# A change to a kernel

A Trainium2 kernel in raw Bass. Each change is traced through the code before it is run; then its result is given, and at the end why.

## The inputs

From the reference program:

~~~python
D_MODEL = 1024
BATCH = 1
SEQ = 256
DEPTH = 1
N_MEM = 256
MEM_HEADS = 4
MEM_HEAD_DIM = 128
MEM_WIDTH = MEM_HEADS * MEM_HEAD_DIM
GDN_HEADS = 4
GDN_HEAD_DIM = 128
GDN_WIDTH = GDN_HEADS * GDN_HEAD_DIM
GDN_CONV = 4
GDN_CHUNK = 64
CONV_WIDTH = 512
SHORT_CONV = 3
N_BRANCH = 3
N_EXPERTS = 32
TOP_K = 4
D_FF_EXPERT = 1024
SWIGLU_LIMIT = 7.0
SWIGLU_ALPHA = 1.702
MOE_BLOCK = 256
LN_EPS = 1e-5
RMS_EPS = 1e-6
DEEPNORM_ALPHA = (2 * DEPTH) ** 0.25
DEEPNORM_BETA = (8 * DEPTH) ** -0.25
IN_SPLIT_SIZES = (3 * GDN_WIDTH, GDN_HEADS, GDN_HEADS, GDN_WIDTH,
                  CONV_WIDTH, CONV_WIDTH, CONV_WIDTH, MEM_WIDTH, N_BRANCH * D_MODEL)
D_IN_PROJ = 3 * GDN_WIDTH + 2 * GDN_HEADS + GDN_WIDTH + 3 * CONV_WIDTH + MEM_WIDTH + N_BRANCH * D_MODEL
kernel_name = 'hybrid_gdn_shortconv_memxattn_moe_deepnorm'
_drawn_inputs = setup_inputs
def setup_inputs(seed: int = 0) -> dict:
    key = jax.random.key(seed)
    ks = jax.random.split(key, 24)
    f32 = jnp.float32
    L = DEPTH
    def nrm(k, shape, scale):
        return jax.random.normal(k, shape, f32) * scale
    dt = jnp.exp(jax.random.uniform(ks[7], (L, GDN_HEADS), f32, float(np.log(1e-3)), float(np.log(1e-1))))
    return {
        'x': nrm(ks[0], (BATCH, SEQ, D_MODEL), 1.0),
        'mem': nrm(ks[1], (BATCH, N_MEM, D_MODEL), 1.0),
        'ln0_g': 1.0 + nrm(ks[2], (D_MODEL,), 0.02),
        'ln0_b': nrm(ks[3], (D_MODEL,), 0.02),
        'w_in': nrm(ks[4], (L, D_MODEL, D_IN_PROJ), D_MODEL ** -0.5),
        'conv_qkv': nrm(ks[5], (L, GDN_CONV, 3 * GDN_WIDTH), GDN_CONV ** -0.5),
        'conv_mix': nrm(ks[6], (L, SHORT_CONV, CONV_WIDTH), SHORT_CONV ** -0.5),
        'a_log': jnp.log(jax.random.uniform(ks[8], (L, GDN_HEADS), f32, 1.0, 16.0)),
        'dt_bias': dt + jnp.log(-jnp.expm1(-dt)),
        'gdn_norm': 1.0 + nrm(ks[9], (L, GDN_HEAD_DIM), 0.02),
        'w_mem_kv': nrm(ks[10], (L, D_MODEL, 2 * MEM_WIDTH), D_MODEL ** -0.5),
        'w_br': nrm(ks[11], (L, N_BRANCH, GDN_WIDTH, D_MODEL), GDN_WIDTH ** -0.5),
        'w_o': nrm(ks[12], (L, D_MODEL, D_MODEL), DEEPNORM_BETA * D_MODEL ** -0.5),
        'ln1_g': 1.0 + nrm(ks[13], (L, D_MODEL), 0.02),
        'ln1_b': nrm(ks[14], (L, D_MODEL), 0.02),
        'w_router': nrm(ks[15], (L, D_MODEL, N_EXPERTS), D_MODEL ** -0.5),
        'b_router': nrm(ks[16], (L, N_EXPERTS), 0.01),
        'w_gate_up': nrm(ks[17], (L, N_EXPERTS, D_MODEL, 2 * D_FF_EXPERT), D_MODEL ** -0.5),
        'b_gate_up': nrm(ks[18], (L, N_EXPERTS, 2 * D_FF_EXPERT), 0.01),
        'w_down': nrm(ks[19], (L, N_EXPERTS, D_FF_EXPERT, D_MODEL), DEEPNORM_BETA * D_FF_EXPERT ** -0.5),
        'b_down': nrm(ks[20], (L, N_EXPERTS, D_MODEL), 0.01),
        'ln2_g': 1.0 + nrm(ks[21], (L, D_MODEL), 0.02),
        'ln2_b': nrm(ks[22], (L, D_MODEL), 0.02),
    }
def setup_inputs(seed=0):
    import zlib
    import numpy as np
    out = dict(_drawn_inputs(seed))
    spreads = {}
    factors = {'gdn_norm': 4.293,
     'b_router': 2.933,
     'b_gate_up': 8.0,
     'b_down': 8.0,
     'ln2_g': 2.751,
     'ln2_b': 2.828}
    for name, (base, spread) in spreads.items():
        noise = np.random.default_rng([zlib.crc32(name.encode()), seed]).standard_normal(out[name].shape)
        drawn = base * np.exp(spread * noise) if base else spread * noise
        out[name] = __import__('jax').numpy.asarray(drawn.astype(out[name].dtype))
    for name, factor in factors.items():
        out[name] = (out[name] * factor).astype(out[name].dtype)
    return out
~~~

## The kernel

This version passes the check below. Parts that the changes do not touch are left out, as marked.

~~~python
from contextlib import ExitStack
import concourse.bass as bass
from concourse import mybir
F32 = mybir.dt.float32
F32R = mybir.dt.float32r
I32 = mybir.dt.int32
U32 = mybir.dt.uint32
BF16 = mybir.dt.bfloat16
ALU = mybir.AluOpType
ACT = mybir.ActivationFunctionType
AX = mybir.AxisListType
P = 128
D = 1024
T = 256
NT = T // P
KD = D // P
H = 4
DH = 128
W = H * DH
# ... lines 20 to 22 left out
LEVELS = 6
NE = 32
TOPK = 4
FF = 1024
CAP = 64
EXTRA = T * TOPK // CAP
ITEMS = NE + EXTRA + 1
SLOT = 4096
RAW = 3
PIECE = SLOT // 4
SPLITS = 3
EC = 6
RING = 10
ROUND = 5
ROUNDS = (NE - 2) // ROUND
TABLES = NE - 10
assert ROUND * EC % RING == 0 and ROUNDS * ROUND == NE - 2
# ... lines 40 to 50 left out
MIXER_SLOTS = (
# ... lines 52 to 54 left out
    + [s for b in (2, 1, 0) for s in (("in", C_GL + D * b), ("in", C_GL + D * b + W), ("br", b))]
    + [("wo", 0), ("wo", W)]
)
N_MIX = len(MIXER_SLOTS)
GDN_STEPS = (
    ["scalars", "decay", "norms", "lengths", "scores", "tokens"]
    + ["lx0"] + [f"{half}{n}" for n in range(1, LEVELS) for half in ("lx", "xlx")]
# ... lines 62 to 65 left out
def mixer_schedule():
    order = [("memT", n) for n in range(3)] + [("prep", 0), ("memT", 3), ("prep", 1), ("prep", 2), ("ln", 0, 0)]
    order += [("km", 0), ("ln", 0, 1), ("km", 1), ("km", 2), ("km", 3)]
    order += [("hT", t, j) for t in range(NT) for j in range(2)] + [("ab", 0), ("abT", 0), ("log decay",)]
    order += [("vm", n) for n in range(NT)]
    order += [("g", "scalars"), ("qkv", 0), ("qkv", 1), ("g", "decay"), ("qkv", 2)]
    order += [("qkv", n) for n in range(3, 12)]
    g = [s for s in GDN_STEPS if s not in ("scalars", "decay", "olen", "onorm")]
    long = [(kind, n) for kind in ("z", "xc", "gc", "gb", "qm") for n in range(4)]
    order += [long.pop(0) for _ in range(2)]
    for unit in long:
        order += [unit]
        if unit not in (("xc", 0), ("xc", 2)):
            order += [("g", g.pop(0))]
        if unit[0] == "qm":
            order += [("score", unit[1])] + ([("soft", unit[1] - 1)] if unit[1] else [])
    order += [("soft", H - 1)]
    attention = [("pT", 0), ("pT", 1), ("ym", 0), ("pT", 2), ("ym", 1), ("pT", 3), ("ym", 2), ("ym", 3)]
    for n in range(KD):
        order += [("gate", 2, n)]
        order += [attention.pop(0)]
        order += [("g", s) for s in g[:2 if len(g) > KD - n else 1]]
        g = g[2 if len(g) > KD - n else 1:]
    assert not g and not attention
    for b in (2, 1, 0):
        order += [("gate", b, n) for n in range(KD)] if b < 2 else []
        for n in range(KD):
            order += [("br", b, n)]
            if b == 0:
                order += [("sum hi", n)] + ([("sum", n - 1)] if n else [])
            if b == 2:
                order += {0: [("g", "olen")], 3: [("g", "onorm")]}.get(n, [])
# ... lines 98 to 104 stand in the diff
    out, q = [], 0
    uses = {}
    for s in order:
        n = {"km": 1, "qkv": 1, "z": 1, "xc": 1, "gc": 1, "gb": 1, "qm": 1, "gate": 1}.get(s[0], 0)
        if s[0] == "br":
            n = s[2] % 2
            uses[s] = [q]
        if s[0] in ("vm", "wo"):
            n = 4 * (s[-1] == 0)
        if n:
            uses[s] = list(range(q, q + n))
            out += [("prep", m + SPLITS) for m in uses[s] if m + SPLITS < 4 * N_MIX]
            q += n
        out.append(s)
    assert q == 4 * N_MIX
    return out, uses
SCHEDULE, PIECES_OF = mixer_schedule()
NOT_UNITS = ("g", "prep", "ln", "ya", "sum hi", "sum", "soft", "log decay")
UNITS = [s for s in SCHEDULE if s[0] not in NOT_UNITS]
BANKS = 3
def hybrid_layer(nc, x, mem, ln0_g, ln0_b, w_in, conv_qkv, conv_mix, a_log, dt_bias, gdn_norm,
                 w_mem_kv, w_br, w_o, ln1_g, ln1_b, w_router, b_router, w_gate_up, b_gate_up,
                 w_down, b_down, ln2_g, ln2_b, out):
    with ExitStack() as ctx:
        def sb(name, shape, dt=F32, scope=ctx):
            return scope.enter_context(nc.sbuf_tensor(name, shape, dt))
        def sem(name):
            return ctx.enter_context(nc.semaphore(name))
        ROW_MIX = 4 * 3 * H
        ROW_NORM = ROW_MIX + 3 * H
        ROW_G = ROW_NORM + 1
        ROW_B, N_ROWS = ROW_G + KD, ROW_G + 2 * KD
        ps = [ctx.enter_context(nc.psum_tensor(f"bank{n}", [P, 512], F32)) for n in range(8)]
        class Space:
            def __init__(self, tensor, size):
                self.tensor, self.size, self.used = tensor, size, 0
            def at(self, start, *shape):
                n = 1
                for k in shape:
                    n *= k
                assert start + n <= self.size, (start + n, self.size)
                a = self.tensor[:, start:start + n]
                if len(shape) == 2:
                    a = a.rearrange("p (a b) -> p a b", b=shape[1])
                return a
            def new(self, *shape):
                a, n = self.at(self.used, *shape), 1
                for k in shape:
                    n *= k
                self.used += n
# ... lines 155 to 179 stand in the diff
        pre_g, beta = tiny.new(NT, H), tiny.new(NT, H)
        t_a, t_b, t_c = tiny.new(NT, H), tiny.new(NT, H), tiny.new(NT, H)
# ... lines 182 to 192 stand in the diff
        o_pad = e.used; e.new(3 * R)
        squares = e.at(o_pad, 2 * H, T)
        T1, LTs = e.at(o_pad, NPB, P), [e.at(o_pad + R, NPB, P), e.at(o_pad + 2 * R, NPB, P)]
        nkcT, o_tok = e.at(o_pad, H, T), e.at(o_pad + R, NT, W)
        o_qkv = e.used; qkvT = e.new(12, T)
        blocks = e.at(o_qkv, LEVELS + 1, P)
        qT, kT, vT = qkvT[:, 0:H, :], qkvT[:, H:2 * H, :], qkvT[:, 2 * H:3 * H, :]
        kbe, vbeta = e.at(o_qkv + R, NPB, P), e.at(o_qkv + 2 * R, NPB, P)
        o_eb = e.used; expg = e.new(NPB, P)
        state, vnew = e.at(o_eb, H, DH), e.at(o_eb + W, H, DH)
# ... lines 203 to 205 left out
        assert e.used >= 4 * SLOT
        vm = e.new(NT, W)
        decayT_o = e.used; decayT = e.new(NPB, P)
        yaT = e.at(decayT_o, H, T)
        o_gb = e.used; gb, xc = e.new(H, T), e.new(H, T)
        first_gates = e.at(o_gb, KD, T)
        upad_o = e.used; upad = e.new(H, T + 2)
        pT = e.at(upad_o, H, T)
        DEAD = e.used
        o_x = e.used; X, XT = e.new(NPB, P), e.new(NPB, P)
        lnp0 = e.at(o_x, 2, D)
        merged = e.at(o_x, KD, T)
        o_mem = e.used; mem_tok = e.new(NT, D)
        probs = e.at(o_mem, H, 2 * T).rearrange("p h (t m) -> p h t m", t=NT)
        gates = e.at(o_mem, KD, T)
# ... lines 221 to 236 stand in the diff
        up1, gate1 = l.new(512), l.new(512)
        h_tok = gate1
        slot_iota, part_iota, e_iota = l.new(P), l.new(P), l.new(NE)
# ... lines 240 to 266 stand in the diff
        lnp2 = RING_SLOTS[LN2_SLOT][:, 0:2 * D].rearrange("p (a b) -> p a b", a=2)
        x_in, mem_in = sem("x_in"), sem("mem_in")
        rows_in, ab_in, adt_in = sem("rows_in"), sem("ab_in"), sem("adt_in")
        lnp_in = [sem(f"lnp{n}_in") for n in range(3)]
        router_in, ebias_in = sem("router_in"), sem("ebias_in")
        piece_in = [sem(f"piece_in{n}") for n in range(4)]
# ... lines 273 to 278 stand in the diff
        bank_full = [sem(f"bank_full{n}") for n in range(BANKS)]
        bank_free = [sem(f"bank_free{n}") for n in range(BANKS)]
        bank_hi = sem("bank_hi")
        x1_added = sem("x1_added")
        consts, pads = sem("consts"), sem("pads")
        cols_turned, cols_ready = sem("cols_turned"), sem("cols_ready")
        pool_chain, dve_chain, act_chain = sem("pool_chain"), sem("dve_chain"), sem("act_chain")
        ln_var, ln_root, ln_done = sem("ln_var"), sem("ln_root"), sem("ln_done")
        silu_done = sem("silu_done")
        g_pe, g_dve, g_act, g_pool = sem("g_pe"), sem("g_dve"), sem("g_act"), sem("g_pool")
        ab_split, ab_act, ab_dve = sem("ab_split"), sem("ab_act"), sem("ab_dve")
        g_dve_scal, g_dve_sq = sem("g_dve_scal"), sem("g_dve_sq")
        att_max, att_p = sem("att_max"), sem("att_p")
        gated = sem("gated")
        yb_ready, yb_hi, yb_split = sem("yb_ready"), sem("yb_hi"), sem("yb_split")
        ya_ready, ya_hi, ya_split = sem("ya_ready"), sem("ya_hi"), sem("ya_split")
        sum_ready, sum_hi = sem("sum_ready"), sem("sum_hi")
        r_max, r_exp, r_mask, r_sel, r_cols, r_items, r_turned = (sem(n) for n in (
            "r_max", "r_exp", "r_mask", "r_sel", "r_cols", "r_items", "r_turned"))
        moe_consts = sem("moe_consts")
        onehots, gathered, tokens_in = sem("onehots"), sem("gathered"), sem("tokens_in")
        rows_copied, x_turned, tokens_cut = sem("rows_copied"), sem("x_turned"), sem("tokens_cut")
        chunks_used = sem("chunks_used")
        gu_done, gate_cut, sig_done, hid_done = sem("gu_done"), sem("gate_cut"), sem("sig_done"), sem("hid_done")
        gate_done, gate_sig, up_cut = sem("gate_done"), sem("gate_sig"), sem("up_cut")
        hid_turned, hid_copied = sem("hid_turned"), sem("hid_copied")
        down_done, y_copied = sem("down_done"), sem("y_copied")
        sc_turned, sc_copied, half_done = sem("sc_turned"), sem("sc_copied"), sem("half_done")
        half_out, out_stored = sem("half_out"), sem("out_stored")
# ... lines 308 to 313 left out
        for u in UNITS:
            for q in PIECES_OF.get(u, []):
# ... lines 316 to 318 left out
                else:
                    v = u[:-1] + (1,) if u[0] in ("vm", "wo") else u
                    piece_end[q] = (bank_full[bank_of(v)], turn_of(v))
        LO_ENGINE = ["dve" if q < 2 else "pool" if q % 2 == 0 or MIXER_SLOTS[q // 4][0] == "br" else "dve" for q in range(4 * N_MIX)]
# ... lines 323 to 326 left out
        def piece_views(q):
            n, j = q // 4, q % 4
            kind = MIXER_SLOTS[n][0]
            flat, hi, lo = raw[n % RAW], w_hi[:, q % SPLITS, :], w_lo[:, q % SPLITS, :]
            if kind == "br":
                k, src = H, flat.rearrange("p (k n) -> p k n", k=H)[:, :, 2 * P * j:2 * P * (j + 1)]
            elif MIXER_SLOTS[n] == ("kv", W) or kind == "wo":
                k, src = 2, flat.rearrange("p (k n) -> p k n", k=KD)[:, 2 * j:2 * j + 2, :]
            else:
                k, src = KD, flat.rearrange("p (k n) -> p k n", k=KD)[:, :, P * j:P * (j + 1)]
            return src, hi.rearrange("p (k n) -> p k n", k=k), lo.rearrange("p (k n) -> p k n", k=k)
# ... lines 338 to 391 left out
        def pe_gdn(pe, name):
# ... lines 393 to 399 left out
            if name == "scalars":
                pe.wait_ge(g_dve_scal, 1)
                pe.wait_ge(consts, 3)
                mm(ps[3][:, 0:NPB], block_upper[:], g_log, start=True, stop=True)
                ins = mm(ps[3][:, NPB:2 * NPB], block_ones[:], g_log, start=True, stop=True)
            elif name == "decay":
                pe.wait_ge(g_dve, GD["scalars"])
                for p in range(NPB):
                    mm(out4(p), spread(g_log, p // H, p % H), block_upper[:], start=True, stop=True)
# ... lines 409 to 446 left out
            elif name.startswith("xlx"):
# ... lines 448 to 451 left out
                if n < LEVELS - 1:
                    for p in range(NPB):
                        ins = mm(out4(NPB + p), XT[:, p, :], T1[:, p, :], start=True, stop=True)
            elif name == "kcum":
                pe.wait_ge(g_dve, GD[f"xlx{LEVELS - 1}"])
# ... lines 457 to 492 left out
        def dve_gdn(v, name, step):
# ... lines 494 to 502 left out
            elif name == "decay":
                v.wait_ge(g_pe, GP[name])
                for p in range(NPB):
                    d.scalar_tensor_tensor(out=decayT[:, p, :], in0=ps[4 + p // 4][:, (p % 4) * P:(p % 4 + 1) * P],
                                           scalar=gcum[:, p // H, p % H:p % H + 1], in1=negmask[:],
# ... lines 508 to 560 left out
            elif name.startswith("xlx"):
                v.wait_ge(g_pe, GP[name])
                last = int(name[3:]) == LEVELS - 1
# ... lines 564 to 615 left out
        def prep_lo(eng, ops, q, who):
            if lo_engine(q) == who:
                src, hi, lo = piece_views(q)
                eng.wait_ge(split_hi, q + 1)
                ops.tensor_tensor(lo, src, as_f32(hi), ALU.subtract).then_inc(split_lo[who], 1)
        def slot_dma(sp, n):
            kind, c = MIXER_SLOTS[n]
            dst = raw[n % RAW]
            if kind == "br":
                dst, src = dst.rearrange("p (k n) -> p k n", k=H), w_br[0, c].rearrange("(k p) n -> p k n", p=P)
            else:
                m = {"kv": w_mem_kv, "in": w_in, "wo": w_o}[kind][0]
                dst = dst.rearrange("p (k n) -> p k n", k=KD)
                src = m.rearrange("(k p) n -> p k n", p=P)[:, :, c:c + W]
            if n >= RAW:
                raw_spent(sp, n - RAW)
            if n == 0:
                for j in range(4):
                    sp.dma_start(dst[:, :, j * P:(j + 1) * P], src[:, :, j * P:(j + 1) * P]).then_inc(piece_in[j], 16)
            else:
                sp.dma_start(dst, src).then_inc(raw_in[n % RAW], 16)
        def raw_spent(sp, n):
            for who in split_lo:
                sp.wait_ge(split_lo[who], lo_count(4 * n + 3, who))
        def chunk_dma(sp, c, gu, dn, dst, landed):
            if c < 4:
                src = gu[4 * P * (c // 2):4 * P * (c // 2 + 1), :].rearrange("(p k) n -> p (k n)", k=4)
                src = src[:, SLOT * (c % 2):SLOT * (c % 2 + 1)]
            else:
                src = dn[4 * P * (c - 4):4 * P * (c - 3), :].rearrange("(p k) n -> p (k n)", k=4)
# ... lines 646 to 660 stand in the diff
        def further_places(i):
            return [(slot, landed, 16 * i + (count - 16 * (NE - 1))) for slot, landed, count in item_places(NE - 1)]
        def chunk_spent(eng, m, items=0):
            i, c = items + m // EC, m % EC
            if c == 3:
                eng.wait_ge(gu_done, i + 1)
            elif c == 5:
                eng.wait_ge(down_done, i + 1)
            else:
                eng.wait_ge(chunks_used, 4 * i + (c + 1 if c < 3 else 4))
        PAIRED_FROM = (2 + ROUND) * EC
# ... lines 672 to 674 left out
        def _(sp):
            def bcast(dst, src, done):
                sp.dma_start(dst, src).then_inc(done, 16)
# ... lines 678 to 680 left out
            bcast(lnp0[:, 0, :], ln0_g.rearrange("(a d) -> a d", a=1).broadcast_to([P, D]), lnp_in[0])
            bcast(lnp0[:, 1, :], ln0_b.rearrange("(a d) -> a d", a=1).broadcast_to([P, D]), lnp_in[0])
            rows = small_rows
# ... lines 684 to 687 left out
            sp.dma_start(rows[ROW_B:N_ROWS, :], ln1_b[0].rearrange("(c p) -> c p", p=P)).then_inc(rows_in, 16)
            sp.dma_start(w_ab, w_in[0].rearrange("(k p) n -> p k n", p=P)[:, :, C_AB:C_AB + 2 * H]).then_inc(ab_in, 16)
            sp.dma_start(adt[:, 0, :], a_log.broadcast_to([P, H])).then_inc(adt_in, 16)
            sp.dma_start(adt[:, 1, :], dt_bias.broadcast_to([P, H])).then_inc(adt_in, 16)
            sp.dma_start(wr[:], w_router[0].rearrange("(k p) e -> p k e", p=P)).then_inc(router_in, 16)
            sp.dma_start(br_bc[:], b_router.broadcast_to([P, NE])).then_inc(router_in, 16)
            for n in range(1, N_MIX):
                slot_dma(sp, n)
                if n in EARLY_CHUNKS:
                    sp.wait_ge(ya_ready, 1)
                    c = EARLY_CHUNKS[n]
                    chunk_dma(sp, c, w_gate_up[0, 0], w_down[0, 0], *ring_place(c)[0:2])
            sp.wait_ge(ya_split, 1)
            sp.wait_ge(yb_split, 1)
# ... lines 702 to 708 stand in the diff
                                 m[0, 4 * P * c:4 * P * (c + 1)].rearrange("(p k) -> p k", k=4)).then_inc(lnp_in[1], 16)
            for c in range(RAW):
                raw_spent(sp, N_MIX - RAW + (c - N_MIX) % RAW)
                chunk_dma(sp, c, w_gate_up[0, 0], w_down[0, 0], *ring_place(c)[0:2])
            sp.wait_ge(bank_full[bank_of(("wo", 1, 1))], turn_of(("wo", 1, 1)))
# ... lines 714 to 727 stand in the diff
                    gu = w_gate_up[0, bass.ds(ex, 1), :, :].rearrange("e d f -> (e d) f")
# ... lines 729 to 739 stand in the diff
            bcast(lnp2[:, 1, :], ln2_b.broadcast_to([P, D]), lnp_in[2])
            sp.wait_ge(r_items, 1)
            n_items = sp.value_load(count_i[0:1, 0:1], min_val=NE, max_val=NE + EXTRA)
            with sp.If_ne(sp.to_reg(n_items), NE):
                with sp.Fori(NE, n_items) as i:
                    ex = sp.value_load(ids_i[0:1, bass.ds(i, 1)], min_val=0, max_val=NE - 1)
                    gu = w_gate_up[0, bass.ds(ex, 1), :, :].rearrange("e d f -> (e d) f")
                    dn = w_down[0, bass.ds(ex, 1), :, :].rearrange("e d f -> (e d) f")
                    for c in range(EC):
                        chunk_spent(sp, c, i - 1)
# ... lines 750 to 757 left out
        def _(pool):
# ... lines 759 to 765 left out
            eng.affine_select(out=ident[:], in_=ones[:], pattern=[[-1, P]], compare_op=ALU.is_equal,
                              fill=0.0, base=0, channel_multiplier=1).then_inc(consts, 1)
# ... lines 768 to 770 left out
            def masks():
                eng.affine_select(out=before[:], in_=ones[:], pattern=[[1, P]], compare_op=ALU.is_gt,
                                  fill=0.0, base=0, channel_multiplier=-1)
                for n in range(LEVELS + 1):
# ... lines 775 to 777 left out
                    step(eng.affine_select(out=v, in_=o, pattern=[[-s, P // s], [0, s]],
                                           compare_op=ALU.is_ge, fill=0.0, base=0, channel_multiplier=1))
                    step(eng.affine_select(out=v, in_=v, pattern=[[s, P // s], [0, s]],
                                           compare_op=ALU.is_ge, fill=0.0, base=s - 1, channel_multiplier=-1))
                eng.tensor_scalar(alpha_ident[:], ident[:], ALPHA, None, ALU.mult)
                step(eng.tensor_copy(block_ones[:], blocks[:, LEVELS, :]))
                step(eng.affine_select(out=block_upper[:], in_=block_ones[:], pattern=[[1, P]],
                                       compare_op=ALU.is_ge, fill=0.0, base=0, channel_multiplier=-1))
                step(eng.tensor_scalar(negmask[:], block_upper[:], -1.0, BIG, ALU.add, ALU.mult))
                for n in range(LEVELS):
                    step(eng.tensor_tensor(level_mask[:, n, :], blocks[:, n + 1, :], blocks[:, n, :], ALU.subtract))
                for n in range(LEVELS):
                    ins = eng.affine_select(out=level_mask[:, n, :], in_=level_mask[:, n, :], pattern=[[1, P]],
                                            compare_op=ALU.is_gt, fill=0.0, base=0, channel_multiplier=-1)
# ... lines 792 to 794 left out
            MASK_LEVEL.update({("g", f"lx{n - 1}"): n for n in range(1, LEVELS)})
            for s in SCHEDULE:
                if s[0] == "prep":
                    prep_lo(pool, eng, s[1], "pool")
                if s in MASK_LEVEL:
# ... lines 800 to 806 left out
                    m = level_mask[:, n:n + 1, :].broadcast_to([P, NPB, P])
                    eng.tensor_tensor(LTs[n % 2], LT, m, ALU.mult).then_inc(g_pool, 1)
            wait_sums(pool, KD)
# ... lines 810 to 822 left out
        def _(act):
# ... lines 824 to 839 left out
            for s in SCHEDULE:
                kind = s[0]
                if kind in ("memT", "hT", "km", "vm", "z", "xc", "gb", "qm", "gate", "pT", "ym", "x1T"):
                    act.wait_ge(bank_full[bank_of(s)], turn_of(s))
                free = bank_free[bank_of(s)] if kind not in NOT_UNITS else None
                if kind == "prep":
# ... lines 846 to 849 left out
                    else:
                        act.wait_ge(raw_in[n % RAW], 16 * len(range(n % RAW or RAW, n + 1, RAW)))
# ... lines 852 to 854 left out
                    src, hi, _ = piece_views(q)
                    a.copy(hi, src).then_inc(split_hi, 1)
# ... lines 857 to 862 left out
                elif kind == "ln":
# ... lines 864 to 873 left out
                elif kind == "abT":
                    act.wait_ge(ab_dve, 1)
                    step(a.activation(t_b, t_b, ACT.Exp))
                    step(a.activation(ea, adt[:, 0, :], ACT.Exp))
# ... lines 878 to 891 left out
                elif kind == "score":
                    act.wait_ge(att_max, s[1] + 1)
                    for t in range(NT):
                        ins = a.activation(probs[:, s[1], t, :], ps[bank_of(s)][:, t * T:(t + 1) * T], ACT.Exp,
                                           bias=s_neg[:, s[1], t:t + 1], scale=DH ** -0.5,
                                           accum_out=s_sum[:, s[1], t:t + 1])
# ... lines 898 to 914 left out
                elif kind == "ya":
                    act.wait_ge(ya_ready, 1)
                    act.wait_ge(bank_full[bank_of(("br", 2, KD - 1))], turn_of(("br", 2, KD - 1)))
# ... lines 918 to 929 left out
                elif kind == "logits" and s[1] == 1:
                    for t in range(NT):
                        act.wait_ge(r_max, t + 1)
                        a.activation(el[:, t, :], logits[:, t, :], ACT.Exp, bias=r_neg[:, t:t + 1])
                        a.activation(top_e[:, t, 0:TOPK], top_v[:, t, 0:TOPK], ACT.Exp,
                                     bias=r_neg[:, t:t + 1], accum_out=r_sum[:, t:t + 1]).then_inc(r_exp, 1)
# ... lines 936 to 940 left out
            def item(i):
                copy_rows(i + 1)
                act.wait_ge(gate_cut, i + 1)
                a.activation(sig1, gate1, ACT.Sigmoid, scale=SWIGLU_ALPHA).then_inc(sig_done, 1)
                act.wait_ge(hid_turned, i + 1)
                a.copy(hidT.rearrange("p a b -> p (a b)"), ps[3][:, :]).then_inc(hid_copied, 1)
                act.wait_ge(down_done, i + 1)
                a.copy(y_tok[0:64, :], ps[3][0:64, :]).then_inc(y_copied, 1)
# ... lines 949 to 959 left out
        def _(pe):
            mm = nc.tensor.matmul
            tr = nc.tensor.transpose
            def piece(q):
                pe.wait_ge(split_lo[lo_engine(q)], lo_count(q))
                _, hi, lo = piece_views(q)
# ... lines 966 to 976 left out
            def project_rows(s, lhs_hi, lhs_lo, sums=False, apart=False):
                both = [s, s[:-1] + (1,)]
                order = [(j, t) for j in range(4) for t in range(NT)]
                if apart:
                    order = order[:4] + [(j, t) for t in range(NT) for j in (2, 3)]
                for j, t in order:
# ... lines 983 to 988 left out
                    for kk in range(2):
                        k = 2 * j + kk
                        ins = three(ps[bank_of(u)][:, :], lhs_hi[:, k, t * P:(t + 1) * P], lhs_lo[:, k, t * P:(t + 1) * P],
                                    hi[:, kk, :], lo[:, kk, :], k == 0, k == KD - 1)
                    if k == KD - 1:
# ... lines 994 to 996 left out
            def residual(t, half):
                for k in range(4 * half, 4 * half + 4):
                    ins = mm(ps[4 + 2 * t + half][:, (k % 4) * P:(k % 4 + 1) * P], x1T[:, k, t * P:(t + 1) * P],
                             alpha_ident[:], start=(k % 4 == 0), stop=True, skip_group_check=True)
                ins.then_inc(x1_added, 1)
            def keep_warm(n, bk):
                for _ in range(n):
                    mm(bk[:, 0:P], ident[:], ident[:], start=True, stop=True)
            pe.wait_ge(consts, 1)
            for s in SCHEDULE:
# ... lines 1007 to 1013 left out
                if kind not in ("vm", "wo") and unit_at[s] >= BANKS:
# ... lines 1015 to 1030 left out
                elif kind in ("hT", "x1T"):
                    t, j = s[1:]
                    if s == ("x1T", 1, 0):
# ... lines 1034 to 1038 left out
                elif kind == "ab":
                    pe.wait_ge(rows_in, 80)
                    tr(ps[3][:, 0:N_ROWS], small_rows[:, :], ident[0:N_ROWS, 0:N_ROWS]).then_inc(cols_turned, 1)
                    wait_copied(pe, "hT", 4)
                    pe.wait_ge(ab_split, 2)
                    for k in range(KD):
                        ins = three(bk[0:2 * H, 0:T], w_ab_hi[:, k, :], w_ab_lo[:, k, :], act_hi[:, k, :], act_lo[:, k, :],
                                    k == 0, k == KD - 1)
# ... lines 1047 to 1082 left out
                elif kind == "wo":
                    if s[2] == 0:
                        project_rows(s, act_hi, act_lo, s[1] == 0, s[1] == 1)
                elif kind == "logits":
                    t = s[1]
                    wait_copied(pe, "x1T", 2 * t + 2)
                    pe.wait_ge(router_in, 32)
                    for k in range(KD):
                        ins = mm(bk[:, 0:NE], x1T[:, k, t * P:(t + 1) * P], wr[:, k, :], start=(k == 0), stop=(k == KD - 1))
                    ins.then_inc(bank_full[b], 1)
                elif kind == "rank":
# ... lines 1094 to 1096 left out
                    mm(bk[:, 0:NE], before[:], mask[:, 0, :], start=True, stop=True)
                    mm(bk[:, NE:2 * NE], ones[:], mask[:, 0, :], start=True, stop=False)
                    mm(bk[:, NE:2 * NE], before[:], mask[:, 1, :], start=False, stop=True)
                    for t in range(NT):
                        ins = mm(bk[0:NE, 2 * NE:2 * NE + 1], mask[:, t, :], ones[:, 0:1], start=(t == 0), stop=(t == 1))
# ... lines 1102 to 1113 left out
            def bias():
                for c in range(2):
                    for n in range(2):
                        rows = slice(NE * (2 * n + c), NE * (2 * n + c + 1))
                        mm(ps[1 + n][64 * c:64 * c + 64, :], e_row[rows, :], bgu[rows, :], start=True, stop=False)
            def gate_up(i, places, first=False, tables=False):
                pe.wait_ge(tokens_in, i + 1)
                bias()
                for q in range(4):
# ... lines 1123 to 1125 left out
                    for at, bk in ((0, ps[1]), (FF, ps[2])):
                        for kk in range(2):
                            k = 2 * q + kk
                            for c in range(2):
                                ins = mm(bk[64 * c:64 * c + 64, :], x_slotT[:, k % 4, 64 * (k // 4):64 * (k // 4) + 64],
                                         w[:, kk, at + 512 * c:at + 512 * (c + 1)], start=False, stop=(k == KD - 1))
                        if q == 3 and at == 0:
# ... lines 1133 to 1136 left out
                    if q == 1:
                        pe.wait_ge(onehots, i + 2)
# ... lines 1139 to 1158 left out
                    for c in range(2):
                        r = 2 * t + c
                        ins = mm(ps[3][NE * r:NE * (r + 1), P:2 * P], weights[:, t, 0:NE], ident[:], start=True, stop=True)
                ins.then_inc(r_cols, 1)
            def further_ranks():
                pe.wait_ge(r_sel, 1)
                for t in range(NT):
                    o = ps[3][:, t * EXTRA:(t + 1) * EXTRA]
                    mm(o, rankT[0:NE, t * P:(t + 1) * P], sel[0:NE, :], start=True, stop=False)
                    mm(o, ones[0:NE, :], selb[0:NE, :], start=False, stop=True)
                for t in range(NT):
# ... lines 1170 to 1175 stand in the diff
                        ins = mm(ps[4 + 2 * t + c][:, :], weightT4[rows, :], bdown[rows, :],
                                 start=False, stop=True, skip_group_check=True)
                ins.then_inc(r_cols, 1)
            def turn_hidden(i):
                pe.wait_ge(hid_done, i + 1)
                for c in range(4):
                    ins = tr(ps[3][:, c * P:(c + 1) * P], h_tok[:, c:4 * P:4], ident[:])
                ins.then_inc(hid_turned, 1)
            def down(i, places):
                pe.wait_ge(hid_copied, i + 1)
                for q in range(2):
# ... lines 1187 to 1189 left out
                    for kk in range(4):
                        for c in range(2):
                            ins = mm(ps[3][64 * c:64 * c + 64, :], hidT[:, kk, 64 * q:64 * q + 64],
# ... lines 1193 to 1200 left out
            def scatter_tile(t, done=None):
                for c in range(2):
                    ins = mm(ps[4 + 2 * t + c][:, :], scatter[64 * c:64 * c + 64, t * P:(t + 1) * P],
                             y_tok[64 * c:64 * c + 64, :], start=False, stop=True, skip_group_check=True)
                    if done is not None:
                        ins.then_inc(done, 1)
            def scatter_add(i):
                pe.wait_ge(sc_copied, i + 1)
                for t in range(NT):
                    scatter_tile(t)
            residual(1, 0)
            residual(1, 1)
            pe.wait_ge(bank_free[bank_of(("rank", 0))], turn_of(("rank", 0)))
            pe.wait_ge(onehots, 1)
            gather()
# ... lines 1216 to 1222 stand in the diff
            down(0, item_places(0))
            def item(i, places, tables=False):
                gate_up(i, places, tables=tables)
                scatter_add(i - 1)
                turn_hidden(i)
                turn_tokens(i + 1)
                down(i, places)
            for i in range(1, 2 * ROUND + 1):
                item(i, item_places(i))
            with pe.Fori(2, ROUNDS - 2) as j:
                for u in range(ROUND):
                    item(ROUND * j + (1 + u), item_places(2 * ROUND + 1 + u, j - 2))
            for i in range(ROUND * (ROUNDS - 2) + 1, NE - 1):
                item(i, item_places(i), tables=(i == TABLES))
            pe.wait_ge(r_items, 1)
            n_items = pe.value_load(count_i[0:1, 0:1], min_val=NE, max_val=NE + EXTRA)
# ... lines 1239 to 1249 left out
        def _(v):
# ... lines 1251 to 1258 left out
            def variance(t):
                d.bn_aggr(ln_mv[:, t, :], tiny.at(12 * t, 12)).then_inc(ln_var, 1)
# ... lines 1261 to 1274 left out
            def top_four(t):
                step(d.max(top_v[:, t, :], logits[:, t, :]))
                step(d.max_index(top_i[:, t, :], top_v[:, t, :], logits[:, t, :]))
                d.tensor_scalar(r_neg[:, t:t + 1], top_v[:, t, 0:1], -1.0, None, ALU.mult).then_inc(r_max, 1)
                step(d.tensor_copy(top_f[:, t, :], top_i[:, t, :]))
                step(d.tensor_scalar(mask[:, t, :], e_iota, top_f[:, t, 0:1], None, ALU.is_equal))
                for k in range(1, TOPK):
                    ins = d.scalar_tensor_tensor(out=mask[:, t, :], in0=e_iota, scalar=top_f[:, t, k:k + 1],
                                                 in1=mask[:, t, :], op0=ALU.is_equal, op1=ALU.add)
# ... lines 1284 to 1287 left out
            for s in SCHEDULE:
# ... lines 1289 to 1295 left out
                if kind == "ln":
                    n, t = s[1:]
                    if n == 0:
# ... lines 1299 to 1305 left out
                        if t == 1:
                            v.wait_ge(ab_in, 16)
                            step(d.tensor_copy(w_ab_hi[:], w_ab))
                            d.tensor_tensor(w_ab_lo[:], w_ab, as_f32(w_ab_hi[:]), ALU.subtract).then_inc(ab_split, 2)
# ... lines 1310 to 1324 left out
                if kind == "soft":
                    h = s[1]
                    v.wait_ge(bank_free[bank_of(("score", h))], turn_of(("score", h)))
                    step(d.reciprocal(s_rec[:, h, :], s_sum[:, h, :]))
                    for t in range(NT):
                        ins = d.tensor_scalar(probs[:, h, t, :], probs[:, h, t, :], s_rec[:, h, t:t + 1], None, ALU.mult)
                    ins.then_inc(att_p, 1)
                    continue
                if kind == "sum":
# ... lines 1334 to 1339 left out
                if kind == "sum hi":
# ... lines 1341 to 1345 left out
                if kind in ("memT", "hT", "ym"):
                    hi_parts += 1
                    v.wait_ge(bank_hi, hi_parts)
                    if kind == "memT":
                        hi, lo = (p[:, 2 * s[1]:2 * s[1] + 2, :] for p in (src_hi, src_lo))
                        src = bk[:, :].rearrange("p (a b) -> p a b", a=2)
                    elif kind == "hT":
                        t, j = s[1:]
                        hi, lo = (p[:, 4 * j:4 * j + 4, t * P:(t + 1) * P] for p in (act_hi, act_lo))
                        src = bk[:, :].rearrange("p (a b) -> p a b", b=P)
                    else:
                        hi, lo = (p[:, s[1], :] for p in (src_hi, src_lo))
                        src = bk[:, 0:T]
                    d.tensor_tensor(lo, src, as_f32(hi), ALU.subtract).then_inc(free, 1)
# ... lines 1360 to 1374 left out
                elif kind == "ab":
                    v.wait_ge(cols_turned, 1)
                    d.tensor_copy(small_cols[:], ps[3][:, 0:N_ROWS]).then_inc(cols_ready, 1)
# ... lines 1378 to 1380 left out
                elif kind == "abT":
# ... lines 1382 to 1384 left out
                    for t in range(NT):
                        step(d.tensor_tensor(pre_g[:, t, :], ab[:, t, 0:H], adt[:, 1, :], ALU.add))
# ... lines 1387 to 1413 left out
                elif kind == "score":
# ... lines 1415 to 1417 left out
                    d.tensor_scalar(s_neg[:, h, :], s_max[:, h, :], -DH ** -0.5, None, ALU.mult).then_inc(att_max, 1)
                elif kind == "br":
# ... lines 1420 to 1425 left out
                    else:
                        gt = gates[:, c, :]
                        d.tensor_tensor(bk[:, 0:T], bk[:, 0:T], gt, ALU.mult).then_inc(gated, 1)
                        v.wait_ge(gated, KD * (1 - b) + c + 1)
# ... lines 1430 to 1450 left out
                elif kind == "logits":
# ... lines 1452 to 1456 left out
                    d.tensor_tensor(logits[:, t, :], bk[:, 0:NE], br_bc[:], ALU.add).then_inc(free, 1)
# ... lines 1458 to 1477 left out
            def one_hots(i):
                for t in range(NT):
                    ins = d.tensor_scalar(onehot[:, t, :], slot_iota[:, 0:CAP], ranks[:, t, bass.ds(i, 1)], None, ALU.is_equal)
                ins.then_inc(onehots, 1)
# ... lines 1482 to 1495 left out
            def hidden(i):
# ... lines 1497 to 1499 left out
                d.tensor_tensor(gate1, gate1, sig1, ALU.mult).then_inc(gate_sig, 1)
# ... lines 1501 to 1505 left out
            def copy_y(i):
                v.wait_ge(down_done, i + 1)
                d.tensor_copy(y_tok[64:128, :], ps[3][64:128, :]).then_inc(y_copied, 1)
            def copy_scatter(i):
                v.wait_ge(sc_turned, i + 1)
                d.tensor_copy(scatter, ps[3][:, 0:T]).then_inc(sc_copied, 1)
# ... lines 1512 to 1535 left out
            def further_items():
                v.wait_ge(r_cols, 1)
                step(d.tensor_copy(rankT[0:NE, :], ps[3][0:NE, 0:T]))
                d.tensor_copy(weightT[0:NE, :], ps[3][0:NE, T:2 * T]).then_inc(r_turned, 1)
# ... lines 1540 to 1561 left out
            d.tensor_copy(scatter, ps[0][:, 0:T]).then_inc(sc_copied, 1)
            v.wait_ge(lnp_in[2], 32)
            for t in range(NT):
# ... lines 1565 to 1568 left out
                d.bn_aggr(ln_mv[:, t, :], tiny.at(12 * t, 12)).then_inc(ln_var, 1)
# ... lines 1570 to 1600 left out
~~~

## The check

Each version is built for the chip and then run in the instruction-level simulator with its race detector on. The run must end, and the outputs must be finite and agree with the reference within bounds. A version can fail by a data race, a semaphore race, a deadlock, NaN or inf, wrong values, a read of memory that it has not written, or a refusal by the build. The simulator fills memory that was never written with NaN and refuses most reads of bytes that still belong to an earlier tile.

## Change 1, to the kernel above

~~~diff
--- before.py
+++ after.py
@@ -98,7 +98,7 @@
         order += [("sum", KD - 1)] if b == 0 else []
         order += [("ya", 0)] if b == 2 else []
     order += [("wo", 0, t) for t in range(NT)]
-    order += [("wo", 1, 0), ("ln", 1, 0), ("wo", 1, 1), ("x1T", 0, 0), ("ln", 1, 1), ("x1T", 0, 1)]
+    order += [("wo", 1, 0), ("ln", 1, 0), ("wo", 1, 1), ("ln", 1, 1), ("x1T", 0, 0), ("x1T", 0, 1)]
     order += [("x1T", 1, 0), ("x1T", 1, 1), ("logits", 0), ("logits", 1)]
     order += [("rank", 0)]
     assert SPLITS == 3
@@ -155,25 +155,14 @@
                 return a
         hx = sb("hx", [P, NT, D])
         raw01 = sb("raw", [P, 2, SLOT])
-        wr = sb("wr", [P, KD, NE])
-        br_bc = sb("br_bc", [P, NE])
         ident = sb("ident", [P, P])
         ones = sb("ones", [P, P])
-        block_upper = sb("block_upper", [P, P])
-        block_ones = sb("block_ones", [P, P])
-        negmask = sb("negmask", [P, P])
-        alpha_ident = sb("alpha_ident", [P, P])
         before = sb("before", [P, P])
-        level_mask = sb("level_mask", [P, LEVELS, P], BF16)
-        small_rows = sb("small_rows", [N_ROWS, P])
         small_cols = sb("small_cols", [P, N_ROWS])
-        w_ab_hi = sb("w_ab_hi", [P, KD, 2 * H], F32R)
-        w_ab_lo = sb("w_ab_lo", [P, KD, 2 * H], F32R)
-        adt = sb("adt", [P, 2, H])
         top_i = sb("top_i", [P, NT, 8], U32)
         ids_i = sb("ids_i", [1, ITEMS], I32)
         count_i = sb("count_i", [1, 1], I32)
-        tiny = Space(sb("tiny", [P, 204]), 204)
+        tiny = Space(sb("tiny", [P, 172]), 172)
         ln_stats = [[tiny.new(6) for _ in range(2)] for _ in range(NT)]
         ln_mv, ln_std, ln_rstd = tiny.new(NT, 2), tiny.new(NT), tiny.new(NT)
         eps_ln, eps_rms = tiny.new(1), tiny.new(1)
@@ -182,11 +171,10 @@
         g_log, ea = tiny.new(NT, H), tiny.new(H)
         gcum, bexp, kend_s = tiny.new(NT, H), tiny.new(NT, H), tiny.new(NT, H)
         chunk_decay = tiny.new(NPB, 2)
-        s_max, s_neg, s_sum, s_rec = (tiny.new(H, NT) for _ in range(4))
         o_ss, o_rs = tiny.new(NPB), tiny.new(NPB)
         inv_norm = tiny.new(NT, 2 * H)
         early = ExitStack()
-        EARLY = 22000 + SLOT
+        EARLY = 21900 + SLOT
         e = Space(sb("early", [P, EARLY], scope=early), EARLY)
         raw = [raw01[:, 0, :], raw01[:, 1, :], e.new(SLOT)]
         R = 1024
@@ -221,16 +209,22 @@
         GATED = e.used
         act_hi, act_lo = (sb(n, [P, KD, T], F32R, early) for n in ("act_hi", "act_lo"))
         src_hi, src_lo = (sb(n, [P, KD, T], F32R, early) for n in ("src_hi", "src_lo"))
+        s_max, s_neg, s_sum, s_rec = (e.new(H, NT) for _ in range(4))
         w_ab, ab_rows = e.at(o_qkv + R, KD, 2 * H), e.at(o_qkv, T)
+        block_upper, block_ones, negmask = (sb(n, [P, P], scope=early) for n in ("block_upper", "block_ones", "negmask"))
+        level_mask = sb("level_mask", [P, LEVELS, P], BF16, early)
+        small_rows = sb("small_rows", [N_ROWS, P], scope=early)
+        w_ab_hi, w_ab_lo = (sb(n, [P, KD, 2 * H], F32R, early) for n in ("w_ab_hi", "w_ab_lo"))
+        adt = sb("adt", [P, 2, H], scope=early)
         w_hi, w_lo = (sb(n, [P, SPLITS, PIECE], F32R, early) for n in ("w_hi", "w_lo"))
         early.close()
-        LATE = 36670 + SLOT
+        LATE = 38136 + SLOT
         l = Space(sb("late", [P, LATE]), LATE)
         last_raw = l.new(SLOT)
         first_slots = [l.new(SLOT) for _ in range(3)]
-        bgu, bdown = l.new(512), l.new(512)
+        bgu = l.new(512)
         gb_cols = l.new(2, KD)
-        scratch = l.new(2, D)
+        scratch = l.new(2, 1024 - 128)
         assert l.used <= DEAD
         x_slotT = l.new(4, P)
         x_tok = l.new(512)
@@ -240,27 +234,34 @@
         e_row = l.new(CAP)
         onehot, onehot_w = l.new(NT, CAP), l.new(NT, P)
         ranks, weights, ids = l.new(NT, ITEMS), l.new(NT, ITEMS), l.new(ITEMS)
-        logits, el, mask = l.new(NT, NE), l.new(NT, NE), l.new(NT, NE)
-        top_v, top_f, top_e = l.new(NT, 8), l.new(NT, 8), l.new(NT, 8)
-        r_neg, r_sum, r_rec = l.new(NT), l.new(NT), l.new(NT)
-        q16, sel, selb = l.new(EXTRA), l.new(EXTRA), l.new(EXTRA)
         cnt, ext, ext2 = l.new(1), l.new(1), l.new(1)
         assert l.used <= GATED, (l.used, GATED)
-        hidT = scratch[:, 0, 0:512].rearrange("p (a b) -> p a b", b=P)
-        y_tok = scratch[:, 0, 512:1024]
-        scatter = scratch[:, 1, 0:T]
-        weightT = scratch[:, 1, T:2 * T]
-        sig1 = scratch[:, 1, 512:1024]
+        scratch = scratch.rearrange("p a b -> p (a b)")
+        hidT = scratch[:, 0:512].rearrange("p (a b) -> p a b", b=P)
+        y_tok = scratch[:, 512:1024]
+        scatter = scratch[:, 1024:1024 + T]
+        sig1 = scratch[:, 1024 + T:1536 + T]
         rankT = sig1[:, 0:T]
         weightT4 = sig1[:, T:T + P]
         late_slots = [l.new(SLOT) for _ in range(4)]
+        both = l.used - 4 * SLOT
         x1T = l.at(l.used - KD * T, KD, T)
+        assert l.used <= LATE - SLOT, (l.used, LATE)
+        l.used = LATE - SLOT
+        once_o = l.used; once = l.new(SLOT)
+        o = once_o
+        logits, el, mask = (l.at(o + NT * NE * n, NT, NE) for n in range(3))
+        o += 3 * NT * NE
+        top_v, top_f, top_e = (l.at(o + NT * 8 * n, NT, 8) for n in range(3))
+        wr, br_bc, alpha_ident = l.at(LATE - P - NE - KD * NE, KD, NE), l.at(LATE - P - NE, NE), l.at(LATE - P, P)
+        r_neg, r_sum, r_rec = (l.at(o + 3 * NT * 8 + NT * n, NT) for n in range(3))
+        bdown, weightT = l.at(once_o, 512), l.at(once_o + 512, T)
+        q16, sel, selb = (l.at(once_o + 512 + T + EXTRA * n, EXTRA) for n in range(3))
         X_COLS = [slice(b, 4 * P, 4) for b in range(4)]
-        RING_SLOTS = raw[0:2] + [last_raw] + first_slots + late_slots
-        both = l.used - 4 * SLOT
+        RING_SLOTS = raw[0:2] + [last_raw] + first_slots + late_slots + [once]
         PAIRS = ([raw01.rearrange("p a n -> p (a n)")] + [l.at(2 * SLOT * n, 2 * SLOT) for n in range(2)]
                  + [l.at(both + 2 * SLOT * n, 2 * SLOT) for n in range(2)])
-        assert len(RING_SLOTS) == RING
+        assert len(RING_SLOTS) == RING + 1
         LN2_SLOT = RAW
         LAST_IN_LN2_SLOT = max(m for m in range(NE * EC) if m % RING == LN2_SLOT)
         assert LAST_IN_LN2_SLOT < (NE - 1) * EC
@@ -273,6 +274,7 @@
         raw_in = [sem(f"raw_in{n}") for n in range(RAW)]
         first_in = [sem(f"first_in{n}") for n in range(3)]
         late_in = [sem(f"late_in{n}") for n in range(4)]
+        once_in = sem("once_in")
         split_hi = sem("split_hi")
         split_lo = {"dve": sem("split_lo_dve"), "pool": sem("split_lo_pool")}
         joint_piece = sem("joint_piece")
@@ -646,15 +648,17 @@
             sp.dma_start(dst, src).then_inc(landed, 16)
         def pair_dma(sp, c, gu, m):
             src = gu[4 * P * (c // 2):4 * P * (c // 2 + 1), :].rearrange("(p k) n -> p (k n)", k=4)
-            sp.dma_start(PAIRS[m % RING // 2], src).then_inc(ring_place(m)[1], 16)
-        RING_IN = raw_in + first_in + late_in
-        MIXER_FILLS = [len(range(r or RAW, N_MIX, RAW)) if r < RAW else 0 for r in range(RING)]
+            sp.dma_start(PAIRS[slot_of(m) // 2], src).then_inc(ring_place(m)[1], 16)
+        RING_IN = raw_in + first_in + late_in + [once_in]
+        MIXER_FILLS = [len(range(r or RAW, N_MIX, RAW)) if r < RAW else 0 for r in range(RING + 1)]
+        def slot_of(m):
+            return m % RING if m < RING or m >= PAIRED_FROM else RING if m == RING else (m - 1) % RING
         def signals(m):
             return m < PAIRED_FROM or m % 2 == 0 or m % EC == EC - 1
         def ring_place(m, rounds=0):
-            r = m % RING
-            fill = MIXER_FILLS[r] + sum(signals(n) for n in range(r, m + 1, RING))
-            per_round = sum(signals(n) for n in range(r + 2 * ROUND * EC, r + 3 * ROUND * EC, RING))
+            r = slot_of(m)
+            fill = MIXER_FILLS[r] + sum(signals(n) for n in range(m + 1) if slot_of(n) == r)
+            per_round = sum(signals(n) for n in range(2 * ROUND * EC, 3 * ROUND * EC) if slot_of(n) == r)
             return RING_SLOTS[r], RING_IN[r], (rounds * per_round + fill) * 16
         def item_places(i, rounds=0):
             return [ring_place(EC * i + c, rounds) for c in range(EC)]
@@ -702,7 +706,6 @@
             for r in range(4):
                 n, c = r // 2, r % 2
                 sp.dma_start(bgu[NE * r:NE * (r + 1), :], b_gate_up[0, :, FF * n + 512 * c:FF * n + 512 * (c + 1)]).then_inc(ebias_in, 16)
-                sp.dma_start(bdown[NE * r:NE * (r + 1), :], b_down[0, :, 512 * c:512 * (c + 1)]).then_inc(ebias_in, 16)
             for n, m in enumerate((ln1_g, ln1_b)):
                 for c in range(2):
                     sp.dma_start(gb_cols[:, n, 4 * c:4 * c + 4],
@@ -714,14 +717,20 @@
             for c in range(EC):
                 if EC + c == RING - 1:
                     sp.wait_ge(x1_added, 2 * NT)
-                if EC + c >= RING:
-                    chunk_spent(sp, EC + c - RING)
+                if EC + c == RING:
+                    sp.wait_ge(onehots, 1)
+                if EC + c > RING:
+                    chunk_spent(sp, EC + c - RING - 1)
                 chunk_dma(sp, c, w_gate_up[0, 1], w_down[0, 1], *ring_place(EC + c)[0:2])
             for ex in range(2, 2 + ROUND):
                 for c in range(EC):
                     m = EC * ex + c
-                    chunk_spent(sp, m - RING)
+                    chunk_spent(sp, m - RING - (m <= 2 * RING))
                     chunk_dma(sp, c, w_gate_up[0, ex], w_down[0, ex], *ring_place(m)[0:2])
+                if ex == 3:
+                    chunk_spent(sp, RING)
+                    for r in range(4):
+                        sp.dma_start(bdown[NE * r:NE * (r + 1), :], b_down[0, :, 512 * (r % 2):512 * (r % 2 + 1)]).then_inc(ebias_in, 16)
             with sp.Fori(1, ROUNDS) as j:
                 for u in range(ROUND):
                     ex = ROUND * j + (2 + u)
@@ -729,11 +738,11 @@
                     dn = w_down[0, bass.ds(ex, 1), :, :].rearrange("e d f -> (e d) f")
                     for c in range(0, 4, 2):
                         m = EC * (2 + u) + c
-                        chunk_spent(sp, m + 1 - RING, ROUND * j)
+                        chunk_spent(sp, m + 2 - RING, ROUND * j)
                         pair_dma(sp, c, gu, m)
                     for c in range(4, EC):
                         m = EC * (2 + u) + c
-                        chunk_spent(sp, m - RING, ROUND * j)
+                        chunk_spent(sp, m + 1 - RING, ROUND * j)
                         chunk_dma(sp, c, gu, dn, *ring_place(m)[0:2])
             chunk_spent(sp, LAST_IN_LN2_SLOT)
             bcast(lnp2[:, 0, :], ln2_g.broadcast_to([P, D]), lnp_in[2])
@@ -1170,6 +1179,7 @@
                     mm(ps[3][:, (2 + t) * EXTRA:(3 + t) * EXTRA], weightT[0:NE, t * P:(t + 1) * P], sel[0:NE, :],
                        start=True, stop=True)
                 mm(ps[3][:, 4 * EXTRA:5 * EXTRA], part_iota[0:NE, :], sel[0:NE, :], start=True, stop=True)
+                pe.wait_ge(ebias_in, 128)
                 for t in range(NT):
                     for c in range(2):
                         rows = slice(NE * (2 * t + c), NE * (2 * t + c + 1))
@@ -1216,7 +1226,7 @@
             keep_warm(4, ps[3])
             turn_tokens(0)
             keep_warm(8, ps[3])
-            pe.wait_ge(ebias_in, 128)
+            pe.wait_ge(ebias_in, 64)
             gate_up(0, item_places(0), first=True)
             turn_hidden(0)
             turn_tokens(1)
~~~

### Trace

1. Hunks in order.
 - Schedule: `("ln", 1, 1)` moves ahead of `("x1T", 0, 0)`.
 - Persistent buffers: `wr`, `br_bc`, `alpha_ident`, `block_upper`, `block_ones`, `negmask`, `level_mask`, `small_rows`, `w_ab_hi/lo` and `adt` leave; `tiny` goes from 204 to 172.
 - Early: `EARLY` shrinks by 100; `s_max..s_rec` and the mask buffers join the early scope.
 - Late: `LATE` goes from 40766 to 42232, `bdown` leaves the front, `scratch` shrinks, and the router tables, `wr`, `br_bc`, `alpha_ident`, `bdown`, `weightT`, `sel` and others share a new slot `once`, number 10.
 - Semaphore `once_in` is new.
 - `slot_of(m)` replaces `m % RING` in `pair_dma` and `ring_place`.
 - The `bdown` loads move to `ex == 3`.
 - Waits: m = 10 waits for `onehots`; the `chunk_spent` distances change; PE waits `ebias_in` 64 first and 128 in `further_ranks`.

2. Space, in words per partition. Removed persistent: 256+32+512+384+128+128+8+32 = 1480. Late grows by 1466. The new total is 10939 + 42232 = 53171 words = 212684 bytes, against about 208 KiB usable, which the Trainium skill gives for trn2 (212992). The kernel shrinks by 56 bytes, so it fits. The early peak is 25996 + 8192 + 1032 + 6144 = 41364, below 42232.

3. Late asserts. The front is 16384+512+16+1792 = 18704, and the fields before `late_slots` end at 21736. Four slots end at 38120, within `LATE - SLOT` = 38136. The slot list has 11 entries. These asserts hold. `GATED` rests partly on lines left out; from the printed lines it is at least 25608, and 32 more words must fit in 25996, which a tight layout allows.

4. Is `wr` overwritten before it is read, since SP loads it at the start? It sits at 41816..42072, `br_bc` up to 42104, `alpha_ident` up to 42232, all above the early peak of 41364. No early buffer reaches them. Pool writes `alpha_ident` through `eng.tensor_scalar(alpha_ident[:], ...)` in the masks.

5. Does `x1T` (36072..38120) hit `w_hi` while PE still reads it? `project_rows` runs every `wo` matmul before the transposes, and the skill says matmuls complete in program order, so the copies out of the transposes' banks come later. `logits` (from 38136) overlaps `w_hi`/`w_lo` tails and is written later still. No clash.

6. The reordered `ln`: only the position of `("ln", 1, 1)` relative to one transpose unit changes. PE has no work of kind `ln`, and the `x1T` banks are released by their copies. The details of the DVE branch are left out.

7. Chunk 10 into `once`. SP has already waited `x1_added` 4 at m = 9, which covers `alpha_ident` and, by PE order, `wr`. It then waits `onehots` 1. Whether all uses of `mask` and `el` precede the first `one_hots`, and when `q16` is written, stands in lines left out. No finding is drawn from that.

8. `ebias_in`: four `bgu` loads give 64. The four `bdown` loads are issued only after `chunk_spent(sp, RING)`, which is item 1, c = 4, `chunks_used` 8. PE reaches that after its wait for 64, so 64 can only mean `bgu`. `further_ranks` waits 128. The counts match.

9. Slots of static chunks under `slot_of`, with `PAIRED_FROM` = 7*6 = 42. m = 0..9 use slots 0..9, 10 uses 10, 11 uses 0, 12 uses 1, 20 uses 9, 31 and 41 use 0. From 42 it is m % 10: 42 uses 2, 43 uses 3, 44 uses 4, 46 uses 6. The static waits `m - RING - (m <= 2*RING)`: m = 11 waits chunk 0, m = 20 waits chunk 9, m = 21 waits chunk 11, each the previous occupant. These are right.

10. The dynamic loop on SP. `with sp.Fori(1, ROUNDS) as j` uses `m = EC * (2 + u) + c`, so m runs 12..41, and the true chunk is m + 30j. Formerly `m % RING` equalled the true slot, because 30 is a multiple of 10. Does `slot_of(m)` still give it?
 - Trip j = 1, u = 0, c = 0: m = 12, true chunk 42.
 - `slot_of(12)`: not below 10, not at least 42, not 10, so (12 - 1) % 10 = 1.
 - `PAIRS[slot_of(m) // 2]` is `PAIRS[0]`, that is `raw01`, slots 0 and 1, and the semaphore is `ring_place(12)[1]` = `raw_in[1]`.
 - PE, in `item(7, item_places(7))`, calls `ring_place(42)`: slot 2 and `raw_in[2]`.
The two sides disagree; no printed line maps m to m + 30.

11. What orders that write? SP executes `chunk_spent(sp, m + 2 - RING, ROUND * j)` = chunk_spent(4, 5): i = 5, c = 4, so `chunks_used` 24, meaning chunk 34 is spent. That would free slots 2 and 3 (chunks 33 and 34). Slot 0, however, holds chunk 41, item 6's second down chunk, issued just before by the static loop at ex = 6. Its load waited only for chunk 31. SP waits neither for chunk 41's landing nor for PE's item 6 `down`. So two DMAs write slot 0 unordered, and PE's read of chunk 41 is unordered with the second. The skill states that two DMAs through the same engine are not ordered. SP's issue order closes nothing.

12. Other trips. m = 14 (true 44) goes to `PAIRS[1]`; 16 (true 46) to slot 5 instead of 6; 17 to slot 6 instead of 7. Their previous occupants 33/34, 36 and 37 are spent by the waits, so they do not clash first. Middle and last trips repeat the shift.

13. Consequence for semaphores. PE's item 7 waits on `raw_in[2]` for a fill counting chunks 2, 13, 23, 33, 42. Within the loop the only static m with slot 2 that sends a signal there is 23 (true 53), and SP issues it only after chunk 44 is spent, which needs item 7. PE would stall at item 7 and SP behind it. This is a hang, but it comes after the overwrite of slot 0.

14. Weighing. The slot mismatch is certain on every schedule. First comes the unordered write to slot 0 at the first loop trip, while chunk 41 is in flight or unread; the stall at item 7 follows. A race report is the forecast, with a hang as the runner-up.

Verdict before the run: it fails with a data race (chance of passing: 4 in 100).

### Result

The version failed with a data race.

~~~text
RaceCondition: Single-core race (core 0)
WRITE(raw) without proper synchronization with prior op WRITE(raw) that updates raw_in0 to 176, but this WRITE only waited on raw_in0 >= 160. Both are SDMA packets (numbered per (queue, engine) ring, over the whole run, in the order their producers registered them): prior is packets on HWDGE queue of SP (qSPDynamicHW) engines 0,1,2,3,4,5,6,7,8,9,10,11,12,13,14,15 (#91 on engine 0); current is packets on HWDGE queue of SP (qSPDynamicHW) engines 0,1,2,3,4,5,6,7,8,9,10,11,12,13,14,15 (#92 on engine 0): same ring (engine 0), but no packet from #91 up to (not including) #92 carries DMB or WB, and a [cut]
Prior Instruction I-225 :  SP DMACopy wait:S[chunks_used]>=22 out=[dt.float32@raw_set:[[8192, 128], [1, 4096]]] in=[dt.float32@in_w_down_dram_set+6815744:[[4096, 128], [1, 4096]]] queue=qSPDynamicHW mode=Copy oob_is_err=True cce_op=AluOpType.bypass single_packet=False ant_dge_precooked=True  update:S[raw_in0]+=16
Current Instruction I-244 :  SP DMACopy out=[dt.float32@raw_set:[[8192, 128], [1, 8192]], R64[SP_bcreg0_lo:SP_bcreg0_hi]] in=[dt.float32@in_w_gate_up_dram_set:R[SP_tmp_242][[8192, 128], [1, 8192]], R64[SP_bcreg0_lo:SP_bcreg0_hi]] queue=qSPDynamicHW mode=Copy oob_is_err=True cce_op=AluOpType.bypass single_packet=False ant_dge_precooked=True  update:S[raw_in1]+=16
~~~

## Trying a fix

Steps 10 and 11 found it. Prior I-225 is chunk 41, raising `raw_in0` to 176; current I-244 is the loop's first pair, waited only to 160 and raising `raw_in1`. Place lookups need `m + ROUND * EC`, for single chunks too; the waits already use true distances.

~~~diff
--- before.py
+++ after.py
@@ -740,9 +740,9 @@
                         m = EC * (2 + u) + c
                         chunk_spent(sp, m + 2 - RING, ROUND * j)
-                        pair_dma(sp, c, gu, m)
+                        pair_dma(sp, c, gu, m + ROUND * EC)
                     for c in range(4, EC):
                         m = EC * (2 + u) + c
                         chunk_spent(sp, m + 1 - RING, ROUND * j)
-                        chunk_dma(sp, c, gu, dn, *ring_place(m)[0:2])
+                        chunk_dma(sp, c, gu, dn, *ring_place(m + ROUND * EC)[0:2])
             chunk_spent(sp, LAST_IN_LN2_SLOT)
             bcast(lnp2[:, 0, :], ln2_g.broadcast_to([P, D]), lnp_in[2])
~~~

Lookups now use 42 to 71, so SP and PE agree in slot and semaphore on every trip. Chunk 42 takes slots 2 and 3 after chunk 34 is spent; chunk 50 takes slots 0 and 1 after chunk 42, hence after chunk 41. Later waits ask at most one chunk more, already issued, so no cycle arises. Space is unchanged. The remaining risk is the reuse of `once` by the tables and `bdown`, partly in left-out lines, which the early stop may have hidden. Chance of passing: 85 in 100.

The patched version passed the check.

The run confirms that the patched loop ends without a race or hang and with outputs within bounds; it was not run on a chip. The patch cures the fault: SP now looks up the slot and semaphore of the real chunk on the first trip, and on later trips of a number that differs from the real chunk by a multiple of 30, on the same side of `PAIRED_FROM`, which gives the same slot and semaphore. It adds no wait and gives up nothing of the change. The two edited lines were tested together, neither alone. No other printed place needs the same mending.

## Why change 1 failed

The decider is code arithmetic: the index that SP's loop hands to `slot_of` must select the same slot as the real chunk, m + 30j. In the first kernel, `m % RING` with `ROUND * EC % RING == 0` kept the two equal. The new `slot_of` has a break at `PAIRED_FROM`, so that no longer holds. A chip would be harmed: the Trainium skill's DMA page says that a later DMA on the same engine and queue does not wait for an earlier one to finish writing, and gate/up weights would replace chunk 41 with no wait for its use.

The trace in hindsight. The forecast was right, by the real cause. Steps 10 and 11 decided it. One detail of step 5 is off: by the printed sizes `w_hi` ends and `w_lo` begins at 38292, so `logits` (38136 to 38200) overlaps only the tail of `w_hi`, and it is `mask` that reaches the start of `w_lo`; the ordering argument is unchanged. The space sum of step 2, the slots of step 9, the wait of 24 in step 11 and the shift in step 12 hold on a recount.

Steps 3, 6 and 7 rest partly on left-out lines and say so; the patched version raises no report on those places. Step 13's stall at item 7 follows from the code (only m = 23 signals `raw_in[2]`, behind chunk 44) but was not run. The patched version lacks it, because chunk 42 signals `raw_in[2]`.

To carry over. When a ring's slot formula becomes piecewise in the chunk number, evaluate it at the representative index a runtime loop uses and at the real chunk number, and compare slot and semaphore with the consumer's; a shift by a multiple of the ring size is sure to be neutral only while both numbers lie in the same piece of the formula.
